# A change to a kernel

A Trainium2 kernel in Tile for eight cores. Each change is traced through the code before it is run; then its result is given, and at the end why.

## The inputs

From the reference program:

~~~python
D_MODEL = 1024
BATCH = 1
SEQ = 512
DEPTH = 1
CTX_LEN = 256
GRID_W = 64
H_A = 8
DK_A = 128
DV_A = 128
W_A = H_A * DV_A
QKV_A = 2 * H_A * DK_A + W_A
CONV_W = 5
H_B = 4
DQK_B = 128
DV_B = 256
W_B = H_B * DV_B
CHUNK = 64
EPS = 1e-6
COL_NAMES = ('a_q', 'a_k', 'a_v', 'a_z', 'a_beta', 'a_alpha',
             'b_q', 'b_k', 'b_v', 'b_o', 'b_z', 'b_i', 'b_f',
             'g_a', 'g_b')
COL_SIZES = (H_A * DK_A, H_A * DK_A, W_A, W_A, 2 * H_A, 2 * H_A,
             H_B * DQK_B, H_B * DQK_B, W_B, W_B, W_B, 2 * H_B, 2 * H_B,
             D_MODEL, D_MODEL)
COL_OFFSETS = tuple(int(o) for o in np.cumsum(COL_SIZES)[:-1])
N_COLS = int(sum(COL_SIZES))
kernel_name = 'hybrid_deltanet_mlstm_prefix_dit'
_drawn_inputs = setup_float32
def setup_float32(seed: int = 0) -> dict:
    key = jax.random.key(0)
    ks = jax.random.split(key, 20)
    f32 = jnp.float32
    def nrm(k, shape, s):
        return jax.random.normal(k, shape, f32) * s
    x = nrm(ks[0], (BATCH, SEQ, D_MODEL), 1.0)
    c = nrm(ks[1], (BATCH, D_MODEL), 1.0)
    ctx = nrm(ks[2], (BATCH, CTX_LEN, D_MODEL), 1.0)
    c_ctx = nrm(ks[3], (D_MODEL,), 1.0)
    ada_w = nrm(ks[4], (DEPTH, D_MODEL, 3 * D_MODEL), 0.5 * D_MODEL ** -0.5)
    ada_b = nrm(ks[5], (DEPTH, 3 * D_MODEL), 0.02)
    norm_g = 1.0 + nrm(ks[6], (DEPTH, D_MODEL), 0.02)
    w_in = nrm(ks[7], (DEPTH, D_MODEL, N_COLS), D_MODEL ** -0.5)
    conv_w = nrm(ks[8], (DEPTH, CONV_W, QKV_A), CONV_W ** -0.5)
    a_log = jnp.log(jax.random.uniform(ks[9], (DEPTH, 2, H_A), f32, 1.0, 16.0))
    dt = jnp.exp(jax.random.uniform(ks[10], (DEPTH, 2, H_A), f32,
                                    math.log(1e-3), math.log(1e-1)))
    dt_bias = dt + jnp.log(-jnp.expm1(-dt))
    norm_a_g = 1.0 + nrm(ks[11], (DEPTH, DV_A), 0.02)
    i_bias = nrm(ks[12], (DEPTH, 2, H_B), 0.1)
    f_bias = jnp.linspace(3.0, 6.0, H_B, dtype=f32) + nrm(ks[13], (DEPTH, 2, H_B), 0.1)
    norm_b_g = 1.0 + nrm(ks[14], (DEPTH, DV_B), 0.02)
    w_pa = nrm(ks[15], (DEPTH, W_A, D_MODEL), W_A ** -0.5)
    w_pb = nrm(ks[16], (DEPTH, W_B, D_MODEL), W_B ** -0.5)
    w_out = nrm(ks[17], (DEPTH, D_MODEL, D_MODEL), D_MODEL ** -0.5)
    final_g = 1.0 + nrm(ks[18], (D_MODEL,), 0.02)
    return {'x': x, 'c': c, 'ctx': ctx, 'c_ctx': c_ctx, 'ada_w': ada_w, 'ada_b': ada_b,
            'norm_g': norm_g, 'w_in': w_in, 'conv_w': conv_w, 'a_log': a_log,
            'dt_bias': dt_bias, 'norm_a_g': norm_a_g, 'i_bias': i_bias, 'f_bias': f_bias,
            'norm_b_g': norm_b_g, 'w_pa': w_pa, 'w_pb': w_pb, 'w_out': w_out,
            'final_g': final_g}
def setup_float32(seed=0):
    import zlib
    import numpy as np
    out = dict(_drawn_inputs(seed))
    spreads = {}
    factors = {'c_ctx': 3.429,
     'ada_b': 4.939,
     'norm_g': 8.0,
     'a_log': 2.745,
     'norm_a_g': 25.98,
     'i_bias': 33.117,
     'norm_b_g': 41.47,
     'final_g': 8.394}
    for name, (base, spread) in spreads.items():
        noise = np.random.default_rng([zlib.crc32(name.encode()), seed]).standard_normal(out[name].shape)
        drawn = base * np.exp(spread * noise) if base else spread * noise
        out[name] = __import__('jax').numpy.asarray(drawn.astype(out[name].dtype))
    for name, factor in factors.items():
        out[name] = (out[name] * factor).astype(out[name].dtype)
    return out
def setup_inputs():
    return {k: jnp.asarray(v).astype(jnp.bfloat16) for k, v in setup_float32(0).items()}
~~~

## The kernel

This version passes the check below. Parts that the changes do not touch are left out, as marked.

~~~python
import numpy as np, ml_dtypes
import concourse.bass as bass
from concourse import mybir
bf = mybir.dt.bfloat16
f32 = mybir.dt.float32
u16 = mybir.dt.uint16
A = mybir.AluOpType
AF = mybir.ActivationFunctionType
P = 128
G = [list(range(8))]
NEG = -1.0e30
EPS = 1e-6
# ... lines 13 to 21 left out
def _consts():
    i = np.arange(P)
    r, c = i[:, None], i[None, :]
    eye = (r == c)
# ... lines 26 to 38 left out
def kernel(tc, ins, outs):
# ... lines 40 to 43 left out
    PE, DV, ACT, PO, SP = nc.tensor, nc.vector, nc.scalar, nc.gpsimd, nc.sync
    def mm(out, lhsT, rhs, start=True, stop=True):
        return PE.matmul(out, lhsT=lhsT, rhs=rhs, start=start, stop=stop)
    def after(inst, earlier, sync=False):
        cls = mybir.DependencyClass.Sync if sync else mybir.DependencyClass.NoSync
        tc.add_manual_dep(inst.ins, earlier.ins.name, mybir.DependencyInfo(cls, mybir.DependencyReason.DATA), reason="order")
    LNEXP, SILU = "natural_log_exp_and_others", "silu_and_others"
    phases = []
    def phase(name):
        p = ACT.preload_act_table_set(name)
        if phases:
            for i in phases[-1][1]:
                after(p, i)
            after(p, phases[-1][0])
        phases.append((p, []))
    def act(out, in_, fn, **kw):
        i = ACT.activation(out, in_, fn, **kw)
        after(i, phases[-1][0])
# ... lines 62 to 69 stand in the diff
                "late": "late", "Cs": "six0", "Cb": "u0", "kth": "Wbk", "ktl": "Wbq",
# ... lines 71 to 77 stand in the diff
            return pjp.tile(list(shape), dt, name=nm, tag="pj")
        def pf(shape=(P, 512), dt=f32, nm="pf"):
            return pfp.tile(list(shape), dt, name=nm, tag="pf")
# ... lines 81 to 84 left out
        CB = S([P, 19, P], bf, "CB")
        CF = S([P, 3, P], f32, "CF")
# ... lines 87 to 132 left out
        ada2 = S([P, 8, P], bf, "ada2")
        gated.append(SP.dma_start(out=ada2[:], in_=adaw[:, :, own(2048)]))
        alg = S([P, 2], bf, "alg"); dtb = S([P, 2], bf, "dtb"); ibb = S([P, 2], bf, "ibb"); fbb = S([P, 2], bf, "fbb")
        nag = S([P, P], bf, "nag"); nbg = S([P, P], bf, "nbg"); fg = S([P, 512], bf, "fg"); xr = S([P, 512], bf, "xr")
        for t, nm in ((alg, "a_log"), (dtb, "dt_bias"), (ibb, "i_bias"), (fbb, "f_bias")):
# ... lines 138 to 143 left out
        def loadbig(name, src):
            wt = S([P, 8, 1024], bf, name)
            for q in range(4):
                gated.append(SP.dma_start(out=wt[:, 2 * q:2 * q + 2], in_=ins[src][0].rearrange("(k p) c -> p k c", p=P)[:, 2 * q:2 * q + 2]))
            return wt
        eye = CB[:, 0]
        U = [CB[:, 1], CB[:, 2]]
        V = [CB[:, 3], CB[:, 4]]
        NG = [CB[:, 5], CB[:, 6]]
        seq = [[0, 1, 2, 3, 4, 5], [1, 0, 5, 4, 3, 2]]
        ones = S([P, P], bf, "ones"); DV.memset(ones[:], 1.0)
        onesf = S([P, P], f32, "onesf"); DV.memset(onesf[:], 1.0)
        epsc = S([P, 1], f32, "epsc"); DV.memset(epsc[:], EPS)
# ... lines 157 to 165 left out
        with tc.collective(replica_groups=G, shared_outs=[ss8[:]], sems=1) as cc:
            (rs,) = cc.sems
            cc.remote_dma_broadcast_einops(ss8[:], ssx[:], remote_sem=rs, repeat="R p f -> S p R f")
            trig0 = cc.last_trigger
            cc.wait_inc(rs, 16, acquire=[ss8[:]])
# ... lines 171 to 187 left out
        def modcol(w, j, out):
            p = pj((P, 4))
            for k in range(8):
                mm(p[:], w[:, k], sc[:, k], k == 0, k == 7)
            DV.tensor_scalar(out, p[:, 0:2], RB[:, 1 + j:2 + j], None, A.add)
            DV.tensor_tensor(out, p[:, 2:4], out, A.add)
# ... lines 194 to 204 left out
        for v, (t0, n) in ((0, (2, 4)), (1, (0, 2))):
            px = pj((P, n * 128))
            for t in range(n):
# ... lines 208 to 210 left out
                mm(px[:, 128 * t:128 * t + 128], xl[:, t0 + t], eye, False, True)
            sl = slice(128 * t0, 128 * (t0 + n))
            act(hm[:, 0, sl], px[:], AF.Identity, bias=shf[:, v:v + 1], scale=sc1[:, v:v + 1])
            DV.scalar_tensor_tensor(uu[:, 0:n * 128], px[:], sc1[:, v:v + 1], hm[:, 0, sl], A.mult, A.subtract)
# ... lines 215 to 221 left out
        for q, dst in ((0, hT), (1, hTl)):
            with tc.collective(replica_groups=G, shared_outs=[dst[:]], sems=1) as cc:
                (rs,) = cc.sems
                cc.remote_dma_broadcast_einops(dst[:], hm[:, q], remote_sem=rs, repeat="R p f -> S p R f")
                trig.append(cc.last_trigger)
                cc.wait_inc(rs, 16, acquire=[dst[:]])
        dg = S([P, 15, P], bf, "dg")
        for j in (5, 6, 7, 8, 9, 10, 11, 12, 13, 14, 0, 1, 2, 3, 4):
            z0 = DV.tensor_scalar(dg[:, j], eye, RB[:, 4 + j:5 + j], None, A.mult)
            after(z0, last_hm)
        kraw = S([P, 776], bf, "kraw"); vraw = S([P, 776], bf, "vraw"); qraw = S([P, 516], bf, "qraw")
        for t, spots in ((kraw, (0, 258, 774)), (vraw, (0, 258, 774)), (qraw, (0, 514))):
# ... lines 234 to 240 stand in the diff
        eyeb = eye.unsqueeze(1).to_broadcast([P, 12, P])
        for l in range(7):
            z0 = DV.tensor_copy((zb[:, l] if l < 6 else Tb[:]).rearrange("p d c f -> p (d c) f"), eyeb)
            after(z0, last_hm)
        Uf = S([P, 2, P], f32, "Uf")
        DV.tensor_copy(Uf[:], CB[:, 1:3])
        warm = pf(nm="warm")
        for _ in range(12):
            mm(warm[:], eye, CB[:, 1:5].rearrange("p a b -> p (a b)"))
# ... lines 250 to 252 left out
        Wpa = loadbig("Wpa", "w_pa")
        DV.tensor_copy(Wz[:, :, 128:132].unsqueeze(3), S1[:].rearrange("p k (a h) -> p k a h", h=8)[:, :, :, bass.ds(vpid, 1)])
# ... lines 255 to 258 left out
        def gproj(w, src, out, evac):
            for k in range(8):
                mm(out, w[:, k], src(k), k == 0, k == 7)
                if k % 2:
                    if k == 7:
                        evac()
                    yield
        def run(g):
            for _ in g:
                pass
        fillers = []
        def fill(n):
            while n > 0 and fillers:
                try:
                    next(fillers[0])
# ... lines 274 to 279 stand in the diff
            p = pool((P, 512), nm=nm)
            yield from gproj(W[nm], lambda k: hT[:, k, ho:ho + n], p[:, 0:n], lambda: DV.tensor_copy(raw[:, ro:ro + n], p[:, 0:n]))
        def gconv(raw, dst, tap, base, do, n, pool=pj):
            p2 = pool((P, 512), nm="cv")
            for j in range(5):
                mm(p2[:, 0:n], dg[:, tap + j], raw[:, base + j:base + j + n], j == 0, j == 4)
                if j == 2:
                    yield
            act(dst[:, do:do + n], p2[:, 0:n], AF.Silu)
            yield
        Gc = S([P, 6, 4], f32, "Gc")
        pg_ = pj((P, 6, 4), nm="pgc")
# ... lines 292 to 295 left out
        run(gin("ak", kraw, 2, 0, 256))
        run(gin("ak", kraw, 262, 256, 512))
        def softplus_parts(y, name):
            ab = S([P, 6, 2], f32, "ab" + name); l1 = S([P, 6, 2], f32, "l1" + name)
            DV.scalar_tensor_tensor(ab[:], y, -1.0, y, A.mult, A.max)
            act(ab[:], ab[:], AF.Exp, scale=-1.0)
            act(l1[:], ab[:], AF.Ln, bias=onesf[:, 0:1])
            return l1
        Ya = S([P, 6, 2], f32, "Ya")
        DV.tensor_tensor(Ya[:], Gc[:, :, 2:4], dtb[:].unsqueeze(1).to_broadcast([P, 6, 2]), A.add)
        l1 = softplus_parts(Ya[:], "a")
        nA = S([P, 2], f32, "nA")
        act(nA[:], alg[:], AF.Exp)
# ... lines 309 to 311 left out
        DV.tensor_tensor(gg[:], gg[:], nA[:].unsqueeze(1).to_broadcast([P, 6, 2]), A.mult)
        ghi = S([P, 6, 2], bf, "ghi"); glo = S([P, 6, 2], bf, "glo")
        DV.tensor_copy(ghi[:], gg[:])
        DV.tensor_tensor(glo[:], gg[:], ghi[:], A.subtract)
        beta = S([P, 6, 2], f32, "beta")
        DV.tensor_scalar(beta[:], Gc[:, :, 0:2], -1.0, 80.0, A.mult, A.min)
        act(beta[:], beta[:], AF.Exp)
        DV.tensor_scalar(beta[:], beta[:], 1.0, None, A.add)
        DV.reciprocal(beta[:], beta[:])
        gvh = S([P, 2, 6, P], bf, "gvh"); gvl = S([P, 2, 6, P], bf, "gvl")
        for d in range(2):
# ... lines 323 to 332 stand in the diff
            for s, lh in enumerate((U[d], V[d], ones[:])):
                o = pn[:, 6 * (2 * s + d):6 * (2 * s + d) + 6]
                mm(o, lh, ghi[:, :, d], True, False)
                mm(o, lh, glo[:, :, d], False, True)
        eg = S([P, 3, 2, 6], f32, "eg")
        act(eg[:].rearrange("p a b c -> p (a b c)"), pn[:, 0:36], AF.Exp)
        E = S([P, 2, 6, P], bf, "E")
        for d in range(2):
            for h in range(2):
                p = pj((P, 3, P), nm="E")
                for i in range(3):
                    mm(p[:, i], U[d], gvh[:, d, 3 * h + i], True, False)
                    mm(p[:, i], U[d], gvl[:, d, 3 * h + i], False, True)
                act(E[:, d, 3 * h:3 * h + 3], p[:], AF.Exp)
        pk = pj((P, 16), nm="pk")
# ... lines 348 to 351 left out
        act(lnr[:, 0:6], pk[:, 0:6], AF.Ln, bias=epsc[:])
        act(rkq[:, 0:6], lnr[:, 0:6], AF.Exp, scale=-0.5)
        act(irk[:], lnr[:, 0:6], AF.Exp, scale=0.5)
        rk = rkq[:, 0:6]
        rkb = rk.unsqueeze(2).to_broadcast([P, 6, 2])
# ... lines 357 to 360 left out
        pkk = [pj((P, 3, P), nm="kk") for _ in range(2)]
        for c in range(6):
            mm(pkk[c // 3][:, c % 3], kc[:, 128 * c:128 * c + 128], kc[:, 128 * c:128 * c + 128])
# ... lines 364 to 385 stand in the diff
        qd = S([P, 2, 512], bf, "qd")
        rq = S([P, 4], f32, "rq")
# ... lines 388 to 392 left out
        def g_if():
            DV.tensor_copy(Wb[:, :, 384:388].unsqueeze(3), S2[:].rearrange("p k (a h) -> p k a h", h=4)[:, :, :, bass.ds(vhead, 1)])
            pif = pf((P, 6, 4), nm="pif")
            for t in range(6):
                for k in range(8):
                    mm(pif[:, t], tokpart(k, t), Wb[:, k, 384:388], k == 0, False)
                for k in range(8):
                    mm(pif[:, t], hTl[:, k, 128 * t:128 * t + 128], Wb[:, k, 384:388], False, k == 7)
                yield
            DV.tensor_copy(Mc[:], pif[:])
            DV.tensor_tensor(Yb[:], Mc[:, :, 2:4], fbb[:].unsqueeze(1).to_broadcast([P, 6, 2]), A.add)
            DV.tensor_tensor(ig[:], Mc[:, :, 0:2], ibb[:].unsqueeze(1).to_broadcast([P, 6, 2]), A.add)
            l1b = softplus_parts(Yb[:], "b")
            DV.scalar_tensor_tensor(lf[:], Yb[:], 0.0, l1b[:], A.min, A.subtract)
            for d in range(2):
                for n in range(1, 6):
                    c, cp = seq[d][n], seq[d][n - 1]
                    DV.tensor_tensor(lfp[:, c, d:d + 1], lfp[:, cp, d:d + 1], lf[:, cp, d:d + 1], A.add)
        def g_kt():
            p = pf((P, 6, P), bf, nm="kt")
            for t in range(6):
                PE.transpose(p[:, t], kc[:, 128 * t:128 * t + 128], eye)
                if t % 3 == 2:
                    if t == 5:
                        DV.tensor_copy(kt[:], p[:])
                        for c in (0, 1, 2, 5, 3, 4):
                            for d in range(2):
                                PO.tensor_scalar(KQ[:, d, c, 0], kt[:, c], ckd[:, c, d:d + 1], None, A.mult)
                        for c in range(6):
                            for d in range(2):
                                if c < 3:
                                    DV.tensor_scalar(KV[:, d, c, 0], kt[:, c], cke[:, c, d:d + 1], None, A.mult)
                                else:
                                    ACT.activation(KV[:, d, c, 0], kt[:, c], AF.Copy, scale=cke[:, c, d:d + 1])
                    yield
        def g_vt():
            p = pf((P, 6, P), bf, nm="vt")
            for t in range(6):
                PE.transpose(p[:, t], vc[:, 128 * t:128 * t + 128], eye)
                if t % 3 == 2:
                    if t == 5:
                        DV.tensor_copy(vt[:], p[:])
                        for c in range(6):
                            for d in range(2):
                                if c in (1, 5):
                                    ACT.activation(KV[:, d, c, 1], vt[:, c], AF.Copy, scale=cvb[:, c, d:d + 1])
                                else:
                                    DV.tensor_scalar(KV[:, d, c, 1], vt[:, c], cvb[:, c, d:d + 1], None, A.mult)
                    yield
        def g_q():
            yield from gin("aq", qraw, 2, 256, 512, pool=pf)
        def g_cq():
            yield from gconv(qraw, qc, 0, 0, 0, 512, pool=pf)
            DV.tensor_tensor(qsq[:], qc[:], qc[:], A.mult)
            for d in range(2):
                DV.tensor_tensor(qd[:, d], qc[:], EB[:, d].rearrange("p a b -> p (a b)"), A.mult)
        def g_kq():
            pq_ = pf((P, 16), nm="pq")
            for t in range(4):
                mm(pq_[:, t:t + 1], qsq[:, 128 * t:128 * t + 128], ones[:, 0:1])
            DV.tensor_copy(rq[:], pq_[:, 0:4])
            p = pf((P, 4, P), nm="kq")
            for i in range(4):
                mm(p[:, i], kc[:, 256 + 128 * i:384 + 128 * i], qc[:, 128 * i:128 * i + 128])
            for i in range(4):
                for d in range(2):
                    DV.scalar_tensor_tensor(KQ[:, d, 2 + i, 1], p[:, i], rk[:, 2 + i:3 + i], ET[:, d, i], A.mult, A.mult)
            yield
        kT = S([P, 768], bf, "kT"); qT = S([P, 512], bf, "qT")
        klo = S([P, 768], bf, "klo"); qlo = S([P, 512], bf, "qlo")
        def g_bqk(wn, hi, lo, o, n):
            p = pf((P, n), nm=wn)
            for q, hh in enumerate((hT, hTl)):
                for k in range(8):
# ... lines 467 to 472 left out
                    if k % 2 or n == 512:
                        if q and k == 7:
                            ACT.copy(hi[:, o:o + n], p[:])
# ... lines 476 to 488 stand in the diff
            pb = pf((P, 2, 6), nm="pb")
            for d in range(2):
                mm(pb[:, d], Uf[:, d], lf[:, :, d], True, False)
# ... lines 492 to 543 stand in the diff
                for i in range(4):
                    act(e[:, d, i], nMd[:, d, i], AF.Exp, bias=aa[:, 2 + i, d:d + 1])
            yield
        inter = ex[:, 8:16].rearrange("p (i d) -> p i d", d=2)
        vb = S([P, 6, P], bf, "vb")
        def g_bv():
            for t in range(6):
                p = pf((P, P), nm="bv")
                for k in range(8):
                    mm(p[:], tokpart(k, t), Wb[:, k, 0:128], k == 0, k == 7)
                    if k == 3:
                        yield
                ACT.copy(vb[:, t], p[:])
                yield
        zs = S([P, 4, P], bf, "zs")
        zb2 = S([P, 4, P], bf, "zb2"); ob = S([P, 4, P], f32, "ob")
        gsend = S([P, 8, 2, 64], bf, "gsend")
        def g_za():
            for t in range(4):
                p = pf((P, P), nm="za")
                for k in range(8):
                    mm(p[:], hT[:, k, 256 + 128 * t:384 + 128 * t], Wz[:, k, 0:128], k == 0, k == 7)
                    if k == 3:
                        yield
                act(zs[:, t], p[:], AF.Silu)
                yield
        def g_oz():
            for t in range(4):
                p = pf((P, 256), nm="boz")
                for k in range(8):
                    mm(p[:], hP[:, k, 128 * t:128 * t + 128], Wb[:, k, 128:384], k == 0, k == 7)
                    if k % 2 and k < 7:
                        yield
                act(ob[:, t], p[:, 0:128], AF.Tanh, scale=0.5)
                act(zb2[:, t], p[:, 128:256], AF.Silu)
                yield
        def g_g():
            for i, nm in enumerate(("ga", "gb")):
                p = pf(nm=nm)
                tg = S([P, 512], f32, "tg%d" % i)
                def evac():
                    act(tg[:], p[:], AF.Tanh, scale=0.5)
                    DV.tensor_scalar(gsend[:, :, i], tg[:].rearrange("p (s t) -> p s t", t=64), 0.5, 0.5, A.mult, A.add)
                for k in range(8):
                    mm(p[:], W[nm][:, k], hT[:, k, 256:768], k == 0, k == 7)
                    if k == 7:
                        evac()
                    yield
        def steps(g, n):
            for _ in range(n):
                try:
                    next(g)
                except StopIteration:
                    return
                yield
        def switch(name):
# ... lines 600 to 612 stand in the diff
            return t.rearrange("p c (n u b) -> p c n u b", u=2, b=b)[:, :, :, par]
        def half1(t, par, b):
            return t.rearrange("p (n u b) -> p n u b", u=2, b=b)[:, :, par]
        def zstep(l, d):
            b = 1 << l
            pz = 1 - d
            z = pj((P, 6, 64), nm="z")
            for c in range(6):
                mm(z[:, c].rearrange("p (n b) -> p n b", b=b), An[:, d, c], half1(eye if l == 0 else TT[:, d, c], pz, b))
            msk = half1(lvm[:, l, d], pz, b).unsqueeze(1).to_broadcast([P, 6, 64 // b, b])
            DV.copy_predicated(half(zb[:, l, d], pz, b), msk, z[:].rearrange("p c (n b) -> p c n b", b=b))
        def tstep(l, d):
# ... lines 625 to 627 left out
            if l:
                pt = pj((P, 6, 64), nm="ptT")
                for c in range(6):
                    mm(pt[:, c].rearrange("p (n b) -> p n b", b=b), Tb[:, d, c], half1(zl[:, c], pz, b))
                ACT.copy(half(TT[:, d], pz, b), pt[:].rearrange("p c (n b) -> p c n b", b=b))
            pq = pj((P, 6, 64), nm="ptN")
            for c in range(6):
# ... lines 635 to 652 stand in the diff
        z7 = S([P, 6, 64], bf, "z7")
        for d in range(2):
# ... lines 655 to 660 stand in the diff
        for d in range(2):
            lo = H[d]
            for c in range(6):
                mm(x7[lo, c], Tb[lo, d, c, lo], z7[lo, c])
# ... lines 665 to 670 stand in the diff
            for d in range(2):
                mm(p[:, d].rearrange("p a b -> p (a b)"), TT[:, d, c], KV[:, d, c].rearrange("p a b -> p (a b)"))
            if c in (1, 2, 4):
                DV.tensor_scalar(wu[:, :, c], p[:], irk[:, c:c + 1], None, A.mult)
            else:
                ACT.activation(wu[:, :, c], p[:], AF.Copy, scale=irk[:, c:c + 1])
            if c in (5, 3):
                fill(1)
        MT = S([P, 2, 6, P], bf, "MT"); Qt = S([P, 2, 6, P], bf, "Qt")
        Sd = S([P, 2, 6, P], bf, "Sd")
        def mq(n):
            p = pj((P, 2, 256), nm="MQ")
            for d in range(2):
                c = seq[d][n]
# ... lines 685 to 690 left out
            for d in range(2):
                c = seq[d][n]
                if n < 5:
                    DV.scalar_tensor_tensor(MT[:, d, c], eye, eg[:, 2, d, c:c + 1], p[:, d, 0:128], A.mult, A.subtract)
            return p
        def qtil(n, p):
            for d in range(2):
                c = seq[d][n]
                DV.tensor_tensor(Qt[:, d, c], qd[:, d, 128 * (c - 2):128 * (c - 2) + 128], p[:, d, 128:256], A.subtract)
        def sstep(n):
            p = pj((P, 2, P), nm="Sd")
            for d in range(2):
                c = seq[d][n]
                mm(p[:, d], KQ[:, d, c, 0], wu[:, d, c, 1], True, n == 0)
                if n > 0:
                    mm(p[:, d], MT[:, d, c], Sd[:, d, n], False, True)
            ACT.copy(Sd[:, :, n + 1], p[:])
        sstep(0)
# ... lines 709 to 714 stand in the diff
        for n in range(2, 5):
            sstep(n)
            pm_ = mq(n + 1)
            fill(3)
            qtil(n + 1, pm_)
        fill(2)
        po = pj((P, 4, P), nm="po")
        for i in range(4):
            c = 2 + i
            for d in range(2):
# ... lines 725 to 733 stand in the diff
            mm(p_qk[:, i], kT[:, ks], qT[:, qs], True, False)
            mm(p_qk[:, i], kT[:, ks], qlo[:, qs], False, False)
            mm(p_qk[:, i], klo[:, ks], qT[:, qs], False, True)
        kth = S([P, 6, P], bf, "kth"); ktl = S([P, 6, P], bf, "ktl")
        for src, dst in ((kT, kth), (klo, ktl)):
            p = pj((P, 6, P), bf, nm="kthl")
# ... lines 740 to 745 stand in the diff
        wl = wblk[:, 3072:4096].rearrange("p (d i t) -> p d i t", d=2, t=P)
        VW = [S([P, 5, 130], bf, "VW%d" % d) for d in range(2)]
        for d in range(2):
            w = ex[:, 16 + 5 * d:21 + 5 * d]
            DV.tensor_copy(VW[d][:, :, 128], w)
            DV.tensor_tensor(VW[d][:, :, 129], w, VW[d][:, :, 128], A.subtract)
            for n in range(5):
                if d == 0:
                    DV.tensor_scalar(VW[d][:, n, 0:128], vb[:, seq[d][n]], w[:, n:n + 1], None, A.mult)
                else:
                    ACT.activation(VW[d][:, n, 0:128], vb[:, seq[d][n]], AF.Copy, scale=w[:, n:n + 1])
        for d in range(2):
            DV.tensor_tensor(wf[:, d], p_qk[:], e[:, d], A.mult)
            ACT.copy(wh[:, d], wf[:, d])
        fill(6)
        Cs = S([P, 2, 5, 130], f32, "Cs")
        for n in range(5):
            p = pj((P, 2, 130), nm="Cs")
            for d in range(2):
                c = seq[d][n]
# ... lines 766 to 772 left out
            fill(2)
        Cb = S([P, 2, 4, P], bf, "Cb")
        nn = S([P, 2, 4], f32, "nn"); nhl = S([P, 2, 4, 2], bf, "nhl")
        for d in range(2):
            ACT.copy(Cb[:, d], Cs[:, d, 1:5, 0:128])
        DV.tensor_tensor(nn[:], Cs[:, :, 1:5, 128], Cs[:, :, 1:5, 129], A.add)
        DV.tensor_copy(nhl[:, :, :, 0], nn[:])
        DV.tensor_tensor(nhl[:, :, :, 1], nn[:], nhl[:, :, :, 0], A.subtract)
        for d in range(2):
            DV.tensor_tensor(wl[:, d], wf[:, d], wh[:, d], A.subtract)
# ... lines 783 to 789 stand in the diff
                mm(pa[:, i], qT[:, 128 * i:128 * i + 128], Cb[:, d, n])
            pab.append((pa, pb_))
        pden = pj((P, 2, 2, 4, 2), nm="pden")
        for d in range(2):
            for i in range(4):
                qs = slice(128 * i, 128 * i + 128)
                n = seq[d].index(2 + i) - 2
# ... lines 797 to 804 left out
        DV.tensor_tensor(dn2[:], den[:], em[:].rearrange("p i d -> p d i"), A.max)
        DV.scalar_tensor_tensor(den[:], den[:], -1.0, dn2[:], A.mult, A.max)
# ... lines 807 to 849 stand in the diff
            cc.remote_dma_broadcast_einops(ssall[:], ssb[:], remote_sem=rs, repeat="R p f -> S p R f")
            cc.wait_inc(rs, 16, acquire=[ssall[:]])
        ssp = S([P, 2, 5], f32, "ssp")
        DV.tensor_copy(ssp[:].unsqueeze(1), ssall[:].rearrange("p (h u) f -> p h u f", u=2)[:, bass.ds(vhead, 1)])
        rb = S([P, 4], f32, "rb")
        DV.tensor_tensor(rb[:], ssp[:, 0, 0:4], ssp[:, 1, 0:4], A.add)
        act(rb[:], rb[:], AF.Ln, bias=epsc[:], scale=1.0 / 256)
        act(rb[:], rb[:], AF.Exp, scale=-0.5)
        DV.scalar_tensor_tensor(gzb, ob[:], 1.0, zb2[:], A.add, A.mult)
        nbh = S([P, P], f32, "nbh")
        DV.tensor_scalar(nbh[:], nbg[:], 0.5, None, A.mult)
        DV.tensor_tensor(gzb, gzb, nbh[:].unsqueeze(1).to_broadcast([P, 4, P]), A.mult)
        yb = S([P, 4, P], bf, "yb")
        pyb = pj((P, 4, P), bf)
        for i in range(4):
            DV.scalar_tensor_tensor(yb[:, i], hb[:, i], rb[:, i:i + 1], gzb[:, i], A.mult, A.mult)
# ... lines 866 to 879 stand in the diff
            p = pj((P, 8, 64))
            for n in range(8):
                for k in range(8):
                    mm(p[:, n], w[:, k, 128 * n:128 * n + 128], r[:, k], k == 0, k == 7)
            t = S([P, 8, 64], f32, "yt%d" % i)
            DV.tensor_tensor(t[:], p[:], grecv[:, :, i], A.mult)
# ... lines 886 to 890 left out
        pg = pj()
        for h in range(2):
            for q in range(4):
                mm(pg[64 * h:64 * h + 64, 128 * q:128 * q + 128], gcol[:, 4 * h + q:4 * h + q + 1].to_broadcast([P, 64]), eye)
        gate = S([P, 512], f32, "gate")
        ACT.copy(gate[:], pg[:])
        pout = pj()
        for k in range(8):
            for h in range(2):
                mm(pout[64 * h:64 * h + 64, :], yT[:, k], Wo[:, k, 512 * h:512 * h + 512], k == 0, k == 7)
# ... lines 901 to 906 left out
        pf = pj((P, 1))
# ... lines 908 to 914 left out
        with tc.collective(replica_groups=G, shared_outs=[fall[:]], sems=1) as cc:
            (rs,) = cc.sems
            cc.remote_dma_broadcast_einops(fall[:], fin[:], remote_sem=rs, repeat="R p f -> S p R f")
            cc.wait_inc(rs, 16, acquire=[fall[:]])
# ... lines 919 to 925 left out
~~~

## The check

Each version is built for the chip and then run in the instruction-level simulator with its race detector on. The run must end, and the outputs must be finite and agree with the reference within bounds. A version can fail by a data race, a semaphore race, a deadlock, NaN or inf, wrong values, a read of memory that it has not written, or a refusal by the build. The simulator fills memory that was never written with NaN and refuses most reads of bytes that still belong to an earlier tile. Tile gives a tile its slot at its first write; tiles of one tag take their slots in the order in which the code first writes them, while other ready work may be reordered; a deadlock over slots is found when the kernel is built. The race detector takes semaphore waits and drains, with what follows from them, as order. Queue order serves between TensorE's matmuls and transposes, except in the row-tile case below; on another engine it does not order a compute instruction's write after an earlier compute instruction's read, whatever the distance. It also counts as data races, when nothing orders them, two engines on one PSUM bank and 32-partition quadrant, reads included; two matmuls from different row tiles of one tiling mode into one bank and quadrant; and two Pool instructions in which different Q7 cores both read or both write the same 16 partitions, the cores being counted from each operand's start partition. A wait on an engine's compute instruction covers its earlier compute instructions. Most reads of SBUF or PSUM bytes last written under another tensor's name are refused, padding included.

## Change 1, to the kernel above

~~~diff
--- before.py
+++ after.py
@@ -62,8 +62,8 @@
         phases[-1][1].append(i)
         return i
     sb_cm = tc.sbuf_pool(name="sb", bufs=1)
-    pj_cm = tc.psum_pool(name="pj", bufs=6)
-    pf_cm = tc.psum_pool(name="pf", bufs=2)
+    pj_cm = tc.psum_pool(name="pj", bufs=5)
+    pf_cm = tc.psum_pool(name="pf", bufs=3)
     with sb_cm as sb, pj_cm as pjp, pf_cm as pfp, tc.manual_schedule(engines={mybir.EngineType.PE}):
         TAGS = {"hTl": "hl", "wblk": "hl", "zb": "zbwo", "Wpb": "zbwo", "hT": "hw", "Wo": "hw",
                 "ada": "six0", "KV": "six0", "hP": "hpf", "fall": "hpf",
@@ -71,7 +71,7 @@
                 "VW0": "ksq", "VW1": "kraw", "klo": "vraw", "qlo": "qraw",
                 "gvh": "t3a", "MT": "t3a", "gvl": "t3b", "Qt": "t3b", "E": "t3c", "Sd": "t3c", "junk4": "t3c",
                 "kt": "xs", "vt": "xh", "arow": "hm", "Wa3": "six1", "wu": "six1", "uu": "j0", "tg0": "j0", "yb": "j0", "tg1": "j1", "ybs": "j1",
-                "ET": "u0", "EB": "u1", "gz": "u1", "dg": "dgn", "yt1": "eaa", "ob": "eaa", "Uf": "ufn", "nbh": "ufn"}
+                "ET": "u0", "EB": "u1", "oa": "u1", "dg": "dgn", "yt1": "eaa", "ob": "eaa", "Uf": "ufn", "nbh": "ufn"}
         def S(shape, dt, name):
             return sb.tile(shape, dt, name=name, tag=TAGS.get(name, name))
         def pj(shape=(P, 512), dt=f32, nm="pj"):
@@ -234,7 +234,7 @@
             for s in spots:
                 w = 4 if s == 258 else 2
                 DV.memset(t[:, s:s + w], 0.0)
-        acol = S([P, 6, 64], f32, "acol")
+        acol = S([P, 2, 32], f32, "acol")
         DV.memset(acol[:], 0.0)
         zb = S([P, 6, 2, 6, P], bf, "zb")
         Tb = S([P, 2, 6, P], bf, "Tb")
@@ -274,6 +274,13 @@
                     n -= 1
                 except StopIteration:
                     fillers.pop(0)
+        def a2a(src, name):
+            dst = S([P, 8, 64], bf, name)
+            with tc.collective(replica_groups=G, shared_outs=[dst[:]], sems=1) as cc:
+                (rs,) = cc.sems
+                cc.remote_dma_broadcast_einops(dst[:], src, remote_sem=rs, rearrange="R p S f -> S p R f")
+                cc.wait_inc(rs, 16, acquire=[dst[:]])
+            return dst
         kc = S([P, 768], bf, "kc"); vc = S([P, 768], bf, "vc"); qc = S([P, 512], bf, "qc")
         ksq = S([P, 768], bf, "ksq"); qsq = S([P, 512], bf, "qsq")
         def gin(nm, raw, ro, ho, n, pool=pj):
@@ -323,10 +330,11 @@
             for gsrc, gdst in ((ghi, gvh), (glo, gvl)):
                 DV.tensor_tensor(gdst[:, d], V[d].unsqueeze(1).to_broadcast([P, 6, P]), gsrc[:, :, d:d + 1].to_broadcast([P, 6, P]), A.mult)
         phase(SILU)
+        run(gin("av", vraw, 2, 0, 256))
         run(gconv(kraw, kc, 5, 0, 0, 256))
         run(gconv(kraw, kc, 5, 260, 256, 512))
         DV.tensor_tensor(ksq[:], kc[:], kc[:], A.mult)
-        run(gin("av", vraw, 2, 0, 256))
+        run(gin("av", vraw, 262, 256, 512, pool=pf))
         phase(LNEXP)
         pn = pj((P, 64), nm="pn")
         for d in range(2):
@@ -364,22 +372,26 @@
         for d in range(2):
             for c in range(6):
                 DV.scalar_tensor_tensor(An[:, d, c], pkk[c // 3][:, c % 3], nb2[:, c, d:d + 1], E[:, d, c], A.mult, A.mult)
-        run(gin("av", vraw, 262, 256, 512, pool=pf))
         ET = S([P, 2, 4, P], bf, "ET"); EB = S([P, 2, 4, P], bf, "EB")
-        for d in range(2):
-            p = pf((P, 4, P), nm="ET")
-            for i in range(4):
-                mm(p[:, i], gvh[:, d, 2 + i], U[d], True, False)
-                mm(p[:, i], gvl[:, d, 2 + i], U[d], False, False)
-                mm(p[:, i], eye, NG[d], False, True)
-            act(ET[:, d], p[:], AF.Exp)
-            p = pf((P, 4, P), nm="EB")
-            for i in range(4):
-                mm(p[:, i], ghi[:, 2 + i, d:d + 1].to_broadcast([P, P]), U[d], True, False)
-                mm(p[:, i], glo[:, 2 + i, d:d + 1].to_broadcast([P, P]), U[d], False, True)
-            act(EB[:, d], p[:], AF.Exp)
         DV.scalar_tensor_tensor(cke[:], nb2[:], -1.0, eg[:, 0].rearrange("p d c -> p c d"), A.mult, A.mult)
         DV.tensor_tensor(ckd[:], eg[:, 1].rearrange("p d c -> p c d"), rkb, A.mult)
+        def g_et():
+            for d in range(2):
+                p = pf((P, 4, P), nm="ET")
+                for i in range(4):
+                    mm(p[:, i], gvh[:, d, 2 + i], U[d], True, False)
+                    mm(p[:, i], gvl[:, d, 2 + i], U[d], False, False)
+                    mm(p[:, i], eye, NG[d], False, True)
+                    if i == 1:
+                        yield
+                act(ET[:, d], p[:], AF.Exp)
+                yield
+                p = pf((P, 4, P), nm="EB")
+                for i in range(4):
+                    mm(p[:, i], ghi[:, 2 + i, d:d + 1].to_broadcast([P, P]), U[d], True, False)
+                    mm(p[:, i], glo[:, 2 + i, d:d + 1].to_broadcast([P, P]), U[d], False, True)
+                act(EB[:, d], p[:], AF.Exp)
+                yield
         kt = S([P, 6, P], bf, "kt"); vt = S([P, 6, P], bf, "vt")
         KV = S([P, 2, 6, 2, P], bf, "KV")
         KQ = S([P, 2, 6, 2, P], bf, "KQ")
@@ -476,13 +488,16 @@
                             DV.tensor_tensor(lo[:, o:o + n], p[:], hi[:, o:o + n], A.subtract)
                         yield
         bc = S([P, 6, 2], f32, "bc"); aa = S([P, 6, 2], f32, "aa")
-        arow = S([64, 768], f32, "arow")
+        arow = S([64, P], f32, "arow"); rowx = S([1, 64], f32, "rowx"); mpc = S([64, 1], f32, "mpc")
+        DV.memset(rowx[:], 0.0)
+        zero6 = S([1, 6], f32, "zero6")
+        DV.memset(zero6[:], 0.0)
         late = S([P, 4, 512], f32, "late")
         nMd = late[:, 0:2].rearrange("p d (i t) -> p d i t", t=P)
         hb = late[:, 2].rearrange("p (i t) -> p i t", t=P)
         gzb = late[:, 3].rearrange("p (i t) -> p i t", t=P)
         Mcb = S([P, 2, 6], f32, "Mcb")
-        Mcol = S([P, 4, 2], f32, "Mcol"); mcol = S([P, 4, 2], f32, "mcol"); em = S([P, 4, 2], f32, "em")
+        Mcol = S([P, 4, 2], f32, "Mcol"); Mrv = S([P, 4], f32, "Mrv"); mcol = S([P, 4, 2], f32, "mcol"); em = S([P, 4, 2], f32, "em")
         ex = S([P, 36], f32, "ex"); exa = S([P, 36], f32, "exa")
         e = S([P, 2, 4, P], f32, "e")
         def g_sc1():
@@ -492,52 +507,60 @@
                 mm(pb[:, d], onesf[:], lfp[:, :, d], False, True)
             DV.tensor_copy(bc[:], pb[:].rearrange("p d c -> p c d"))
             DV.tensor_tensor(aa[:], ig[:], bc[:], A.subtract)
-            DV.tensor_copy(acol[:].rearrange("p c (d z) -> p c d z", z=32)[:, :, :, 0], aa[:])
+            DV.tensor_copy(acol[:, 0, 0:6], aa[:, :, 0])
+            DV.tensor_copy(acol[:, 1, 0:2], aa[:, 0:2, 1][:, ::-1])
+            DV.tensor_copy(acol[:, 1, 2:6], aa[:, 2:6, 1][:, ::-1])
             yield
         def g_sc2():
-            for n0, n1 in ((0, 2), (2, 6)):
-                pr = pf((P, 512), nm="pr")
-                for n in range(n0, n1):
-                    for d in range(2):
-                        mm(pr[32 * d:32 * d + 32, 128 * (n - n0):128 * (n - n0) + 128], acol[:, seq[d][n], 32 * d:32 * d + 32], CF[:, d])
-                    if n % 2:
-                        if n == n1 - 1:
-                            ACT.copy(arow[:, 128 * n0:128 * n1], pr[0:64, 0:128 * (n1 - n0)])
+            pr = pf((64, P), nm="pr")
+            for d in range(2):
+                mm(pr[32 * d:32 * d + 32], acol[:, d], CF[:, d])
+            DV.tensor_copy(arow[:], pr[:])
+            DV.tensor_tensor_scan(arow[:], arow[:], arow[:], NEG, A.max, A.max)
+            yield
+        def g_sc3():
+            pr2 = pf((1, 64), nm="pr2")
+            mm(pr2[:], arow[:, 127:128], CF[0:64, 0, 0:64])
+            for d in range(2):
+                DV.tensor_tensor_scan(rowx[:, 32 * d + 1:32 * d + 7], pr2[:, 32 * d:32 * d + 6], zero6[:], 0.0, A.max, A.max)
+            yield
+        def g_sc4():
+            pmp = pf((64, 1), nm="pmp")
+            mm(pmp[:], rowx[:], onesf[0:1, 0:1])
+            pmc = pf((P, 2, 6), nm="pmc")
+            mm(pmc[:], onesf[0:1, :], rowx[:].rearrange("p (d n) -> p d n", d=2)[:, :, 1:7])
+            DV.tensor_copy(mpc[:], pmp[:])
+            DV.tensor_scalar(arow[:], arow[:], mpc[:], None, A.max)
+            DV.tensor_copy(Mcb[:], pmc[:])
+            yield
+        def g_sc5():
+            pmt = pf((P, 64), nm="pmt")
+            mm(pmt[:], arow[:], CF[0:64, 0, 0:64])
+            DV.tensor_copy(Mcol[:, :, 0], pmt[:, 2:6])
+            DV.tensor_copy(Mrv[:], pmt[:, 34:38][:, ::-1])
+            yield
+            for d in range(2):
+                pM = pf((P, 4, P), nm="pM")
+                for i in range(4):
+                    n = seq[d].index(2 + i)
+                    row = arow[:] if d == 0 else arow[:, ::-1]
+                    mm(pM[:, i], CF[0:64, 0, 32 * d + n:32 * d + n + 1].to_broadcast([64, P]), row)
+                    if i % 2:
+                        if i == 3:
+                            DV.scalar_tensor_tensor(nMd[:, d], NG[d].unsqueeze(1).to_broadcast([P, 4, P]), 1.0, pM[:], A.mult, A.subtract)
                         yield
-            DV.tensor_tensor_scan(arow[:], arow[:], arow[:], 0.0, A.max, A.max)
-        def g_sc3():
-            for d in range(2):
-                row = arow[32 * d:32 * d + 1, 256:768]
-                if d == 1:
-                    row = row[:, ::-1]
-                pM = pf(nm="pM")
-                mm(pM[:], onesf[32 * d:32 * d + 1, :], row)
-                DV.scalar_tensor_tensor(nMd[:, d], NG[d].unsqueeze(1).to_broadcast([P, 4, P]), 1.0, pM[:].rearrange("p (a b) -> p a b", b=P), A.mult, A.subtract)
-                yield
-                psm = pf((P, 64), nm="psm")
-                mm(psm[:, 16:22], onesf[32 * d:32 * d + 1, :], arow[32 * d:32 * d + 1, 127:768:128])
-                for i in range(4):
-                    n0 = 256 + 128 * i if d == 0 else 640 - 128 * i
-                    mm(psm[:, i:i + 1], arow[32 * d:32 * d + 1, n0:n0 + 128], onesf[32 * d:32 * d + 1, 0:1])
-                DV.tensor_copy(Mcol[:, :, d], psm[:, 0:4])
-                DV.tensor_copy(Mcb[:, d], psm[:, 16:22])
-                yield
-        def g_sc4():
+        def g_sc6():
             prv = pf((P, 4), nm="prv")
-            mm(prv[:], CF[:, 1], Mcol[:, :, 1])
+            mm(prv[:], CF[:, 1], Mrv[:])
             DV.tensor_copy(Mcol[:, :, 1], prv[:])
             DV.tensor_tensor(mcol[:], Mcol[:], bc[:, 2:6], A.add)
             DV.tensor_scalar(exa[:, 0:8].rearrange("p (i d) -> p i d", d=2), mcol[:], -1.0, 80.0, A.mult, A.min)
             for d in range(2):
                 Mp = Mcb[:, d, 1:5] if d == 0 else Mcb[:, d, 1:5][:, ::-1]
                 DV.tensor_tensor(exa[:, 8 + d:16:2], Mp, Mcol[:, :, d], A.subtract)
-                if d == 0:
-                    DV.tensor_tensor(exa[:, 16:21], aa[:, 0:5, 0], Mcb[:, 0, 0:5], A.subtract)
-                else:
-                    DV.tensor_tensor(exa[:, 21:23], aa[:, 0:2, 1][:, ::-1], Mcb[:, 1, 0:2], A.subtract)
-                    DV.tensor_tensor(exa[:, 23:26], aa[:, 3:6, 1][:, ::-1], Mcb[:, 1, 2:5], A.subtract)
-                DV.tensor_tensor(exa[:, 26 + 5 * d:30 + 5 * d], Mcb[:, d, 0:4], Mcb[:, d, 1:5], A.subtract)
-                DV.memset(exa[:, 30 + 5 * d:31 + 5 * d], 0.0)
+            DV.tensor_tensor(exa[:, 16:26].rearrange("p (d n) -> p d n", d=2), acol[:, :, 0:5], Mcb[:, :, 0:5], A.subtract)
+            DV.memset(exa[:, 26:36], 0.0)
+            DV.tensor_tensor(exa[:, 26:36].rearrange("p (d n) -> p d n", d=2)[:, :, 0:4], Mcb[:, :, 0:4], Mcb[:, :, 1:5], A.subtract)
             act(ex[:], exa[:], AF.Exp)
             DV.tensor_scalar(em[:], ex[:, 0:8].rearrange("p (i d) -> p i d", d=2), 128.0 ** 0.5, None, A.mult)
             for d in range(2):
@@ -600,13 +623,16 @@
             phase(name)
             return
             yield
-        run(g_if())
-        phase(SILU)
         g1 = g_bqk("bk", kT, klo, 0, 256)
         g2 = g_bqk("bk", kT, klo, 256, 512)
         g3 = g_bqk("bq", qT, qlo, 0, 512)
-        fillers += [gconv(vraw, vc, 10, 0, 0, 256, pool=pf), gconv(vraw, vc, 10, 260, 256, 512, pool=pf), g_kt(), g_sc1(), g_q(), g_sc2(), g_cq(), g_vt(), g1, steps(g2, 4),
-                    switch(LNEXP), g_sc3(), g_kq(), steps(g2, 8), g_sc4(), steps(g2, 99), g3, g_bv(), switch(SILU), g_g(), g_za(), g_oz()]
+        gvt, gkq = g_vt(), g_kq()
+        fillers += [g_et(), g_kt(), g_if(), g_q(), g_sc1(), switch(SILU), gconv(vraw, vc, 10, 0, 0, 256, pool=pf), g_sc2(),
+                    gconv(vraw, vc, 10, 260, 256, 512, pool=pf), g_sc3(), g_cq(), g_sc4(), gvt, steps(g1, 2), switch(LNEXP), g_sc5(), gkq, steps(g1, 99), g_sc6(), steps(g2, 99), switch(SILU),
+                    g3, g_bv(), g_g(), g_za(), g_oz()]
+        def until(g):
+            while g in fillers:
+                fill(1)
         lvm = CB[:, 7:19].rearrange("p (l d) c -> p l d c", d=2).bitcast(u16)
         TT = zb[:, 0]
         def half(t, par, b):
@@ -635,18 +661,16 @@
                 mm(pq[:, c].rearrange("p (n b) -> p n b", b=b), zl[:, c], half1(eye if l == 0 else Tb[:, d, c], pt_, b))
             ACT.copy(half(Tb[:, d], pt_, b), pq[:].rearrange("p c (n b) -> p c n b", b=b))
         zstep(0, 0)
+        fill(1)
         for l in range(6):
-            if l:
-                fill(2)
-            else:
-                fill(4)
+            zstep(l, 1)
             tstep(l, 0)
-            zstep(l, 1)
-            fill(2)
+            fill(3)
+            if l < 5:
+                zstep(l + 1, 0)
             tstep(l, 1)
             if l < 5:
-                zstep(l + 1, 0)
-        fill(1)
+                fill(3)
         H = (slice(0, 64), slice(64, 128))
         z7p = pj((P, 6, 64), nm="z7")
         x7 = pj((P, 6, 64), nm="x7")
@@ -655,6 +679,8 @@
             lo, hi = H[d], H[1 - d]
             for c in range(6):
                 mm(z7p[lo, c], An[hi, d, c, lo], TT[hi, d, c, hi])
+            if d == 0:
+                fill(1)
         for d in range(2):
             (DV.tensor_copy if d else ACT.copy)(z7[H[d]], z7p[H[d]])
         fill(3)
@@ -665,6 +691,7 @@
         for d in range(2):
             (DV.tensor_copy if d else ACT.copy)(TT[H[d], d, :, H[1 - d]], x7[H[d]])
         fill(3)
+        until(gvt)
         wu = S([P, 2, 6, 2, P], bf, "wu")
         for c in (0, 1, 5, 2, 3, 4):
             p = pj((P, 2, 2, P), nm="wu")
@@ -709,6 +736,7 @@
         m1 = mq(1)
         fill(2)
         sstep(1)
+        until(gkq)
         pm_ = mq(2)
         fill(2)
         qtil(2, pm_)
@@ -725,9 +753,33 @@
                 n = seq[d].index(c)
                 mm(po[:, i], KQ[:, d, c, 1], wu[:, d, c, 1], d == 0, False)
                 mm(po[:, i], Qt[:, d, c], Sd[:, d, n], False, d == 1)
-        while len(fillers) > 3:
-            fill(1)
         junk3 = S([P, P], bf, "junk3")
+        oa = S([P, 4, P], f32, "oa")
+        ACT.copy(oa[:], po[:])
+        ssb = S([P, 5], f32, "ssb")
+        fill(999)
+        grecv = S([P, 8, 2, 64], bf, "grecv")
+        with tc.collective(replica_groups=G, shared_outs=[grecv[:]], sems=1) as cc:
+            (rs,) = cc.sems
+            cc.remote_dma_broadcast_einops(grecv[:].rearrange("p r a t -> p r (a t)"), gsend[:].rearrange("p r a t -> p r (a t)"), remote_sem=rs, rearrange="R p S f -> S p R f")
+            cc.wait_inc(rs, 16, acquire=[grecv[:]])
+        gcl = S([P, 2], f32, "gcl")
+        modcol(ada2, 2, gcl[:])
+        DV.tensor_copy(ssb[:, 4:5], gcl[:, 0:1])
+        Wpb = loadbig("Wpb", "w_pb")
+        Wo = loadbig("Wo", "w_out")
+        phase(LNEXP)
+        DV.tensor_tensor(zs[:], zs[:], nag[:].unsqueeze(1).to_broadcast([P, 4, P]), A.mult)
+        ssa = S([P, 4], f32, "ssa")
+        act(rq[:], rq[:], AF.Ln, bias=epsc[:])
+        act(rq[:], rq[:], AF.Exp, scale=-0.5)
+        DV.tensor_scalar(rq[:], rq[:], 128.0 ** -0.5, None, A.mult)
+        for i in range(4):
+            ACT.activation(junk3[:], oa[:, i], AF.Square, scale=rq[:, i:i + 1], accum_out=ssa[:, i:i + 1])
+        ra = S([P, 4], f32, "ra")
+        act(ra[:], ssa[:], AF.Ln, bias=epsc[:], scale=1.0 / 128)
+        act(ra[:], ra[:], AF.Exp, scale=-0.5)
+        DV.tensor_tensor(ra[:], ra[:], rq[:], A.mult)
         p_qk = pj((P, 4, P), nm="qk")
         for i in range(4):
             ks, qs = slice(256 + 128 * i, 384 + 128 * i), slice(128 * i, 128 * i + 128)
@@ -740,6 +792,14 @@
             for c in range(6):
                 PE.transpose(p[:, c], src[:, 128 * c:128 * c + 128], eye)
             ACT.copy(dst[:], p[:])
+        ya = S([P, 4, P], bf, "ya")
+        pya = pf((P, 4, P), bf, nm="pya")
+        for i in range(4):
+            DV.scalar_tensor_tensor(ya[:, i], oa[:, i], ra[:, i:i + 1], zs[:, i], A.mult, A.mult)
+            PE.transpose(pya[:, i], ya[:, i], eye)
+        yas = S([P, 512], bf, "yas")
+        DV.tensor_copy(yas[:], pya[:].rearrange("p a b -> p (a b)"))
+        yar = a2a(yas[:].rearrange("p (s t) -> p s t", t=64), "yar")
         wblk = S([P, 4096], bf, "wblk")
         wf = wblk[:, 0:2048].bitcast(f32).rearrange("p (d i t) -> p d i t", d=2, t=P)
         wh = wblk[:, 2048:3072].rearrange("p (d i t) -> p d i t", d=2, t=P)
@@ -783,7 +843,7 @@
         fill(6)
         pab = []
         for d in range(2):
-            pa = pj((P, 4, P), nm="pa"); pb_ = pj((P, 4, P), nm="pb")
+            pa = pj((P, 4, P), nm="pa"); pb_ = pf((P, 4, P), nm="pb")
             for i in range(4):
                 n = seq[d].index(2 + i) - 2
                 mm(pb_[:, i], wh[:, d, i], vb[:, 2 + i])
@@ -807,43 +867,11 @@
         rd = S([P, 2, 4], f32, "rd"); rdi = S([P, 2, 4], f32, "rdi")
         DV.reciprocal(rd[:], den[:])
         DV.tensor_tensor(rdi[:], rd[:], inter.rearrange("p i d -> p d i"), A.mult)
-        ssb = S([P, 5], f32, "ssb")
         for i in range(4):
             ACT.activation(hb[:, i], pab[0][0][:, i], AF.Copy, scale=rdi[:, 0, i:i + 1])
             for pp, rr in ((pab[0][1], rd[:, 0]), (pab[1][0], rdi[:, 1]), (pab[1][1], rd[:, 1])):
                 DV.scalar_tensor_tensor(hb[:, i], pp[:, i], rr[:, i:i + 1], hb[:, i], A.mult, A.add)
             ACT.activation(junk3[:], hb[:, i], AF.Square, accum_out=ssb[:, i:i + 1])
-        fill(999)
-        grecv = S([P, 8, 2, 64], bf, "grecv")
-        with tc.collective(replica_groups=G, shared_outs=[grecv[:]], sems=1) as cc:
-            (rs,) = cc.sems
-            cc.remote_dma_broadcast_einops(grecv[:].rearrange("p r a t -> p r (a t)"), gsend[:].rearrange("p r a t -> p r (a t)"), remote_sem=rs, rearrange="R p S f -> S p R f")
-            cc.wait_inc(rs, 16, acquire=[grecv[:]])
-        gcl = S([P, 2], f32, "gcl")
-        modcol(ada2, 2, gcl[:])
-        DV.tensor_copy(ssb[:, 4:5], gcl[:, 0:1])
-        Wpb = loadbig("Wpb", "w_pb")
-        Wo = loadbig("Wo", "w_out")
-        phase(LNEXP)
-        gz = S([P, 4, P], f32, "gz")
-        DV.tensor_tensor(gz[:], zs[:], nag[:].unsqueeze(1).to_broadcast([P, 4, P]), A.mult)
-        ssa = S([P, 4], f32, "ssa")
-        act(rq[:], rq[:], AF.Ln, bias=epsc[:])
-        act(rq[:], rq[:], AF.Exp, scale=-0.5)
-        DV.tensor_scalar(rq[:], rq[:], 128.0 ** -0.5, None, A.mult)
-        for i in range(4):
-            ACT.activation(junk3[:], po[:, i], AF.Square, scale=rq[:, i:i + 1], accum_out=ssa[:, i:i + 1])
-        ra = S([P, 4], f32, "ra")
-        act(ra[:], ssa[:], AF.Ln, bias=epsc[:], scale=1.0 / 128)
-        act(ra[:], ra[:], AF.Exp, scale=-0.5)
-        DV.tensor_tensor(ra[:], ra[:], rq[:], A.mult)
-        ya = S([P, 4, P], bf, "ya")
-        pya = pj((P, 4, P), bf, nm="pya")
-        for i in range(4):
-            DV.scalar_tensor_tensor(ya[:, i], po[:, i], ra[:, i:i + 1], gz[:, i], A.mult, A.mult)
-            PE.transpose(pya[:, i], ya[:, i], eye)
-        yas = S([P, 512], bf, "yas")
-        DV.tensor_copy(yas[:], pya[:].rearrange("p a b -> p (a b)"))
         ssall = S([P, 8, 5], f32, "ssall")
         with tc.collective(replica_groups=G, shared_outs=[ssall[:]], sems=1) as cc:
             (rs,) = cc.sems
@@ -866,14 +894,6 @@
             PE.transpose(pyb[:, i], yb[:, i], eye)
         ybs = S([P, 8, 64], bf, "ybs")
         DV.tensor_copy(ybs[:].rearrange("p s w -> p w s"), pyb[:].rearrange("p a b -> p (a b)").rearrange("p (w s) -> p w s", s=8))
-        def a2a(src, name):
-            dst = S([P, 8, 64], bf, name)
-            with tc.collective(replica_groups=G, shared_outs=[dst[:]], sems=1) as cc:
-                (rs,) = cc.sems
-                cc.remote_dma_broadcast_einops(dst[:], src, remote_sem=rs, rearrange="R p S f -> S p R f")
-                cc.wait_inc(rs, 16, acquire=[dst[:]])
-            return dst
-        yar = a2a(yas[:].rearrange("p (s t) -> p s t", t=64), "yar")
         ybr = a2a(ybs[:], "ybr")
         yy = []
         for r, w, i in ((yar, Wpa, 0), (ybr, Wpb, 1)):
~~~

### Trace

1. The hunks, in order.
 - Pools: `pj` 6 to 5 banks, `pf` 2 to 3.
 - TAGS: `gz` leaves `u1`, `oa` joins `EB` there.
 - `acol` becomes [P,2,32].
 - `a2a` is defined earlier.
 - The `av` projections move ahead.
 - ET/EB become the generator `g_et`.
 - `arow` becomes [64,P]; `rowx`, `mpc`, `zero6`, `Mrv` are new.
 - `g_sc1` to `g_sc4` become `g_sc1` to `g_sc6`.
 - Fillers are reordered and `until` is added.
 - The zstep/tstep order changes, with fills between.
 - `until(gvt)` and `until(gkq)` are placed.
 - `po` is copied to `oa`; branch A's tail, grecv, the weight loads and yar move before `p_qk`.
 - `pb_` and `pya` move to `pf`.

2. Banks: 5+3 = 8, the chip's eight, one tile per bank. Does `pj` run short? `po` is now released by `ACT.copy(oa[:], po[:])`. After that the longest holders are `p_qk` (until `wf`), then two `pa` and `pden`. At most three are held together with a rotating tile beside them, so five suffice.

3. Does `pf` block? `steps(g1, 2)` leaves one "bk" bank half accumulated, yielded after k=3 of the first pass. Then `g_sc5` takes `pmt`, `pM`, `pM` and `gkq` takes `pq_` and `p`, each evacuated by DVE without needing g1. Two free banks serve them if a freed bank may be reused out of ring order. The earlier code held g2 across `g_sc3` and `g_kq` with only two banks, so four tiles passed through the single other bank; a strict ring would have stuck there. `g_sc4` holds two while g1 has not started. At the end, two `pb_` follow `pya`, which `yas` frees. No cycle.

4. `acol`: `DV.memset(acol[:], 0.0)` covers all 64 columns. For d=0, columns 0..5 are chunks 0..5. For d=1, chunks 1,0 go to columns 0,1 and chunks 5,4,3,2 to columns 2..5, which equals `seq[1]`.

5. `g_sc2`: `mm(pr[32*d:32*d+32], acol[:, d], CF[:, d])` has K=128, M=32, N=128, into partitions 0-31 and 32-63 of one bank. Does the second `start` clear the first result's bits? The Trainium skill's PSUM page gives the zero region as bank × written quadrants, so the quadrants are independent, and nothing accumulates here. Both use the same full row range, so no row-tile conflict. All 64 rows of `pr` are written before the copy. Row 32d+n holds chunk seq[d][n] in scan time. `CF[:, 0]` must be the f32 identity and `CF[:, 1]` the reversal; their definition is left out, but the earlier row construction and the `prv` flip used them so.

6. `g_sc3`: the scan in step 5 gives within-chunk maxima from NEG. `arow[:, 127:128]` (K=64, M=1) against the 64x64 identity block puts the chunk maxima in `pr2[0, 0:64]`. The scan writes `rowx[32d+1 : 32d+7]` with initial 0.0; its second max with `zero6` changes nothing because the state is already at least 0. `rowx[32d]` stays 0 from its memset. Operands: one PSUM input and one SBUF input, legal for VectorE.

7. `g_sc4`: `pmp` is `rowx` transposed (K=1, M=64, N=1), so `mpc[32d+n]` is the maximum before chunk n. `tensor_scalar(arow, ..., mpc, None, A.max)` then gives the running maximum. First trip n=0 uses 0; n=5 uses the maximum after n=4. `pmc` takes columns 1:7, the maximum after chunk n, the old meaning of columns 127, 255 and so on. The write into `arow` follows a PE read of column 127; these are ordinary tile accesses, so Tile records that dependency.

8. `g_sc5`: `pmt[t, r] = arow[r, t]`. d=0 takes 2:6. d=1 takes 34:38 reversed, n=5,4,3,2 for i=0..3; `seq[1].index(2+i)` gives 5,4,3,2 too. `pM[:, i]` selects row 32d+n by a one-hot stationary column broadcast to 128; unused rows are written and finite, so no 0·NaN arises. The reversed row restores token time for d=1. `Mrv` is flipped by `CF[:, 1]` in `g_sc6`.

9. `g_sc6`: exa 0:8, 8:16, 16:26 and 26:36 are all written before `act(ex[:], exa[:], AF.Exp)`. Columns 16+5d+n are `acol[d][n] - Mcb[d][n]`, as before. The memset leaves 30 and 35 at zero. Both match the old indices.

10. Table sets. `g_et` and `g_if` use Exp/Ln before `switch(SILU)`; both gconvs and `g_cq` come between it and `switch(LNEXP)`; `g_sc6`'s Exp comes before the last `switch(SILU)`; Tanh and Silu come after. `act` ties each to its preload. The set holding Tanh is unchanged for those calls.

11. Order in the fillers. `g_kt` needs `ckd` and `cke`, now written just above. `g_cq` reads `EB`, made by the first filler. `g_sc1` needs `lf` and `ig` from `g_if`, earlier in the list. `g_kq` needs `qc`, `qsq`, `ET`: earlier too. Could `wu` be traced before KV is full? `until(gvt)` drains through `gvt`. Could `mq(2)` precede `KQ[..., 1]`? `until(gkq)` stands before it. `mq(1)` touches chunks 0 and 1, whose second half no code writes; lines 685 to 690 are left out, but that content does not change.

12. Shared slots. `vraw`'s conv ends before g1 writes `klo`. `qraw` ends in `g_cq` before `qlo` in g3. `gvh`/`gvl` end in `g_et` before `MT`/`Qt`. `EB` ends in `g_cq`, ahead of `gvt`, before `oa`. `ET` ends before `Cb`. `hT` and `hTl` end at `fill(999)` before `Wo` and `wblk`; `zb`, read through `TT` in `wu`, ends before `Wpb`. `kth`/`ktl` follow the last `bk`/`bq` use. `yar`, `yas`, `ya` have no TAGS entry, so no alias. `arow` fits inside the old `hm` slot.

13. zstep/tstep. `TT = zb[:, 0]`, so an order change could spoil data. For d=0 the chain is z(0), t(0), z(1), t(1)...; z(l+1,0) stands after t(l,0). For d=1, z(l,1) then t(l,1), then the next trip. l=5 ends with t(5,1) and no further z. The directions share only the mask and `eye`, both read-only. The `fill(1)` inside the z7 loop writes other banks; the two row ranges of `z7p` go to different quadrants.

14. Branch A's tail. `zs` is written by `g_za` before the in-place product; the gate is now rounded to bf16, about 2^-9 relative, beside `ya`, which is bf16 already. `rq` comes from `g_kq`. `ssb` column 4 and columns 0:4 are all written before the broadcast. `phase(LNEXP)` waits on SILU activations whose matmuls all come earlier on PE, so PE's wait at `pya` cannot close a cycle. The collective order is the same on every core, and each has its own semaphore scope.

15. Space: `acol` falls from 1536 to 256 bytes, `oa` (2048) replaces `gz` in a slot of 2048, and the new tiles are tiny. No shortage.

16. No fault was found. The riskiest access is `pf` rotating under the half-finished g1 bank, closed by evacuations that never wait on g1; next is `KQ[..., 1]` in `mq(2)`, closed by `until(gkq)`. The residual risks are the bf16 `zs` rounding and builder limits on the fp32 one-hot broadcast. The forecast is a pass.

Verdict before the run: it passes the check (chance of passing: 79 in 100).

### Result

The version passed the check.

## Why change 1 passed

A near version read memory that it had not written, or went out of bounds:

~~~text
concourse.bass_interp.WorkerFailure: Worker process crashed during simulation: 1 (exit code 1), 2 (exit code 1), 3 (exit code 1), 4 (exit code 1), 5 (exit code 1), 6 (exit code 1), 7 (exit code 1), 8 (exit code 1)
Worker 1 raised RuntimeError: Attempt to read data for sbuf tensor KV_588 (id: 90) accessed memory that's potentially conflicting with
- ada_111 (line 76, id: 8)
(The other workers' errors are in this exception's `raised`, and on stderr.)
~~~

From that version to this one:

~~~diff
--- before.py
+++ after.py
@@ -627,8 +627,11 @@
         g2 = g_bqk("bk", kT, klo, 256, 512)
         g3 = g_bqk("bq", qT, qlo, 0, 512)
-        fillers += [g_et(), g_kt(), g_if(), g_q(), g_sc1(), steps(g1, 4), g_sc2(), switch(SILU),
-                    gconv(vraw, vc, 10, 0, 0, 256, pool=pf), gconv(vraw, vc, 10, 260, 256, 512, pool=pf), g_cq(),
-                    g_sc3(), steps(g1, 2), g_sc4(), steps(g1, 99), g_vt(), switch(LNEXP), g_sc5(), steps(g2, 2), g_sc6(), g_kq(), steps(g2, 99), switch(SILU),
+        gvt, gkq = g_vt(), g_kq()
+        fillers += [g_et(), g_kt(), g_if(), g_q(), g_sc1(), switch(SILU), gconv(vraw, vc, 10, 0, 0, 256, pool=pf), g_sc2(),
+                    gconv(vraw, vc, 10, 260, 256, 512, pool=pf), g_sc3(), g_cq(), g_sc4(), gvt, steps(g1, 2), switch(LNEXP), g_sc5(), gkq, steps(g1, 99), g_sc6(), steps(g2, 99), switch(SILU),
                     g3, g_bv(), g_g(), g_za(), g_oz()]
+        def until(g):
+            while g in fillers:
+                fill(1)
         lvm = CB[:, 7:19].rearrange("p (l d) c -> p l d c", d=2).bitcast(u16)
         TT = zb[:, 0]
@@ -663,10 +666,10 @@
             zstep(l, 1)
             tstep(l, 0)
-            fill(2 if l else 3)
+            fill(3)
             if l < 5:
                 zstep(l + 1, 0)
             tstep(l, 1)
             if l < 5:
-                fill(2)
+                fill(3)
         H = (slice(0, 64), slice(64, 128))
         z7p = pj((P, 6, 64), nm="z7")
@@ -689,4 +692,5 @@
             (DV.tensor_copy if d else ACT.copy)(TT[H[d], d, :, H[1 - d]], x7[H[d]])
         fill(3)
+        until(gvt)
         wu = S([P, 2, 6, 2, P], bf, "wu")
         for c in (0, 1, 5, 2, 3, 4):
@@ -733,4 +737,5 @@
         fill(2)
         sstep(1)
+        until(gkq)
         pm_ = mq(2)
         fill(2)
~~~

The easiest place to break is the first `wu` matmul. It reads all of `KV[:, d, c]`, whose second half is written only by `g_vt`, a filler. `KV` shares tag `six0` with `ada`, so an unwritten half is a read of `ada`'s bytes, which the message refuses. The message names `KV_588` and `ada_111` but no instruction; the `wu` read is likely the one.

Since `fill` counts yields, the cause can be counted. In the near version the fillers through `g_vt`'s second yield cost 6+2+6+4+1+4+1+4+2+1+2+1+2+2 = 38. The fills before `wu` gave 1+5+4·4+2+1+3+3 = 31. Five more yields were needed just to finish `g_sc4` and the rest of g1 and reach `g_vt` at 36, so `KV[..., 1]` had not been written.

Here the list is reordered, with all of g1 after `gvt`. `gvt` finishes at 6+2+6+4+1+2+1+2+1+2+1+2 = 30. The larger fills give 1+5·6+3+1+3+3 = 41. `until(gvt)` makes this independent of the count: `while g in fillers` drains the list through `gvt`. By the count it finds nothing left to do; reorder and fills alone already suffice. That each alone would pass is not run.

On a chip. No chip run of this version is shown, and a pass in the simulator leaves that open.

The trace in hindsight. The forecast was right. Step 11 decided it: it asked whether `wu` could be traced before KV is full and closed with `until(gvt)`. It made no count: `gvt` ends at yield 30 of 41.

Step 3 is false in "four tiles passed through the single other bank": across the old `g_sc3` and `g_kq` it was six, four `pM`/`psm` plus `pq_` and `p`. Step 13 is false in "share only the mask": each direction reads its own, `lvm[:, l, d]`. Step 1 is false in placing all of branch A's tail and `yar` before `p_qk`: `ya`, `pya`, `yas` and `yar` come after `p_qk` and the `kth`/`ktl` transposes, before `wblk`.

The pass settles the doubts on slot rotation in `pf`, the bf16 `zs` and the builder's view of the fp32 one-hot broadcast. Step 5 rested on the left-out contents of `CF`, and step 11 partly on left-out lines of `mq`.

To carry over. When work that fills a tile is moved among filler generators drained by counted `fill` calls, count the yields up to the producer's last write against the fills before the first read, or find an explicit drain such as `until`.
